# A change to a kernel

A Trainium2 kernel in raw Bass. Each change is traced through the code before it is run; then its result is given, and at the end why.

## The inputs

From the reference program:

~~~python
D_MODEL = 1024
BATCH = 1
SEQ = 512
DEPTH = 4
DEC_BATCH = 8
DEC_SEQ = 1
PAST_LEN = 1024
PAGE_SIZE = 128
N_MIXERS = 3
N_NSA = (DEPTH + 2) // 3
N_GDN = (DEPTH + 1) // 3
N_LRU = DEPTH // 3
NSA_DH = 64
NSA_HEADS = D_MODEL // NSA_DH
NSA_HPG = 4
NSA_KV = NSA_HEADS // NSA_HPG
NSA_Q = NSA_HEADS * NSA_DH
NSA_KVW = NSA_KV * NSA_DH
NSA_IN = NSA_Q + 6 * NSA_KVW + 3 * NSA_HEADS
ROT_DIM = NSA_DH // 4
ROPE_THETA = 500000.0
L_CMP = 32
L_SEL = 64
N_SEL = 16
WINDOW = 512
Q_BLOCK = 128
GDN_DK = 128
GDN_DV = 128
GDN_HEADS = D_MODEL // GDN_DV
GDN_QK = GDN_HEADS * GDN_DK
GDN_VW = GDN_HEADS * GDN_DV
GDN_CONV = 4
GDN_CONV_CH = 2 * GDN_QK + GDN_VW
GDN_IN = GDN_CONV_CH + GDN_VW + 2 * GDN_HEADS
GDN_CHUNK = 64
D_RNN = D_MODEL
LRU_BLOCKS = 8
LRU_BW = D_RNN // LRU_BLOCKS
LRU_CONV = 4
LRU_C = 8.0
D_FF = ((8 * D_MODEL // 3 + 127) // 128) * 128
FFN_CONV = 3
EPS = 1e-6
NEG = -1e30
FORCE = 1e4
kernel_name = 'nsa_gdn_rglru_hybrid_step'
~~~

The reference program's inputs, by name, type and shape:

~~~text
x_prompt: float32 [1, 512, 1024]
x_sample: float32 [8, 1, 1024]
cache_nsa_cmp: float32 [2, 80, 128, 2, 4, 64]
cache_nsa_sel: float32 [2, 80, 128, 2, 4, 64]
state_nsa_win: float32 [2, 8, 512, 2, 4, 64]
state_gdn_S: float32 [1, 8, 8, 128, 128]
state_gdn_conv: float32 [1, 8, 3, 3072]
state_lru_h: float32 [1, 8, 1024]
state_lru_conv: float32 [1, 8, 3, 1024]
state_ffn_conv: float32 [4, 8, 2, 5632]
page_table: int32 [8, 8]
norm_mix_g: float32 [4, 1024]
norm_ffn_g: float32 [4, 1024]
norm_final_g: float32 [1024]
nsa_w_in: float32 [2, 1024, 2608]
nsa_cmp_pe: float32 [2, 2, 32, 64]
nsa_cmp_w: float32 [2, 2, 32, 64, 64]
nsa_w_out: float32 [2, 1024, 1024]
gdn_w_in: float32 [1, 1024, 4112]
gdn_conv_w: float32 [1, 4, 3072]
gdn_A_log: float32 [1, 8]
gdn_dt_bias: float32 [1, 8]
gdn_norm_g: float32 [1, 128]
gdn_w_out: float32 [1, 1024, 1024]
lru_w_in: float32 [1, 1024, 2048]
lru_conv_w: float32 [1, 4, 1024]
lru_conv_b: float32 [1, 1024]
lru_w_ga: float32 [1, 8, 128, 128]
lru_b_ga: float32 [1, 1024]
lru_w_gx: float32 [1, 8, 128, 128]
lru_b_gx: float32 [1, 1024]
lru_lambda: float32 [1, 1024]
lru_w_out: float32 [1, 1024, 1024]
ffn_w_in: float32 [4, 1024, 5632]
ffn_conv_w: float32 [4, 3, 5632]
ffn_w_out: float32 [4, 2816, 1024]
~~~

## The kernel

This version passes the check below. Parts that the changes do not touch are left out, as marked.

~~~python
from contextlib import ExitStack
import concourse.bass as bass
from concourse import mybir
F32 = mybir.dt.float32
F32R = mybir.dt.float32r
BF16 = mybir.dt.bfloat16
I32 = mybir.dt.int32
ACT = mybir.ActivationFunctionType
ALU = mybir.AluOpType
AX = mybir.AxisListType.X
P = 128
D = 1024
# ... lines 13 to 21 left out
CH = 128
NCH = T // CH
HEADS = 16
# ... lines 25 to 27 left out
PCMP = T // 32
CONST_PARTS = [("ident", 128), ("ones", 128), ("neg_upper", 128), ("strict_t", 128), ("same16", 128),
               ("pair16", 128), ("pair32", 128), ("pair64", 128), ("causal", 128), ("rope_swap", 128),
# ... lines 31 to 60 left out
    def ps(self, name, shape, dt=F32):
# ... lines 62 to 67 left out
        self.g, self.ps, self.added = g, ps, added
# ... lines 69 to 133 left out
class Weights:
    def __init__(self, sc, cols, raws, slots, place=None):
        self.raws, self.slots, self.cols = raws, slots, cols
        if place:
            self.raw, self.hi, self.lo = place
        else:
            self.raw = sc.sb("w_raw", [P, raws, cols])
            self.hi = sc.sb("w_hi", [P, slots, cols], F32R)
            self.lo = sc.sb("w_lo", [P, slots, cols], F32R)
# ... lines 143 to 187 left out
    def load(self, sp, u, src, cols=None, parts=None):
# ... lines 189 to 191 left out
        if parts:
            raw = raw[:, 0:cols].rearrange("p (k c) -> p k c", k=parts)
# ... lines 194 to 214 left out
        ps = sc.ps("ps", [P, 2, 512])
# ... lines 216 to 274 left out
        ps = sc.ps("ps", [P, 2, 2, 2, 512])
# ... lines 276 to 508 left out
        self.g, self.ps, self.w, self.first = g, ps, w, first
# ... lines 510 to 529 left out
        mm = three_products(pe, lambda h: self.ps[:, 2 * (m % 3) + h, 0:H], self.w.hi[:, slot, part],
                            self.w.lo[:, slot, part], self.hi[:, kt], self.lo[:, kt], kt == 0, kt == KT - 1)
# ... lines 532 to 584 left out
def lru_stage(nc, d, o, g):
    with ExitStack() as ctx:
# ... lines 587 to 605 left out
        ps = sc.ps("ps", [P, 8, 512])
# ... lines 607 to 715 left out
        def _(dve):
# ... lines 717 to 733 left out
            def recur(n):
                s = n % 2
                bb, decay = root[:, s], a[:, s]
                dve.wait_ge(rooted, n + 1)
                own.did(dve.scalar_tensor_tensor(bb[:, :], decay[:, :], 1.0, bb[:, :], ALU.add, ALU.mult))
# ... lines 739 to 742 left out
                own.did(dve.tensor_tensor_scan(hs[:, n, 0:T], decay[:, 0:T], bb[:, 0:T], 0.0, ALU.mult, ALU.add))
                own.did(dve.tensor_tensor(hs[:, n, T:N], decay[:, T:N], h0[:, n, :], ALU.mult))
# ... lines 745 to 773 left out
GH = 8
GR = 40
def gdn_project(nc, d, o, g, v):
    with ExitStack() as ctx:
# ... lines 778 to 782 left out
        decay = sc.sb("decay", [GH, 1])
# ... lines 784 to 790 left out
        ps = sc.ps("ps", [P, 8, 512])
# ... lines 792 to 808 left out
        spread = sc.sem("spread")
# ... lines 810 to 833 left out
        def _(pe):
# ... lines 835 to 851 left out
            def spread_root(h, t):
# ... lines 853 to 857 left out
                mm.then_inc(spread, 1)
# ... lines 859 to 870 left out
            for c in range(NCH):
                mm = pe.transpose(ps[:, 4, GH * c:GH * c + GH], v.rows[0:GH, c * CH:(c + 1) * CH],
# ... lines 873 to 876 left out
        def _(act):
# ... lines 878 to 881 left out
            for h in range(GH):
                for t in range(3):
# ... lines 884 to 899 left out
                    if h == 0 and t == 1:
# ... lines 901 to 903 left out
                        act.activation(v.rows[32:GR, :].rearrange("p (h n) -> p h n", h=2), ps[32:GR, 6:8, 0:H],
# ... lines 905 to 921 left out
                if h:
                    act.wait_ge(spread, 2 * h)
                act.activation(rs[:, :], ps[:, 6, 0:H], ACT.Sqrt, bias=g.eps[:, 0:1]).then_inc(rooted, 1)
                if h == 0:
                    act.wait_ge(abs_done, 1)
                    act.activation(decay[:, :], heads_w[:, 0:1], ACT.Exp)
                    act.activation(soft[:, 1, :], soft[:, 1, :], ACT.Exp, scale=-1.0).then_inc(exp_done, 1)
        @block.vector
        def _(dve):
            own = Steps(dve, dve_own)
            dve.memset(pre[:, :, 0:3], 0.0)
            dve.memset(v.rows[:, :], 0.0).then_inc(zeroed, 1)
# ... lines 934 to 936 left out
            for i in range(2 * GH):
                k = i if i < GH else 32 + i - GH
                dve.tensor_copy(v.spread[:, i, :], g.ident[:, k:k + 1].to_broadcast([P, P]))
            dve.wait_ge(small_in, 80)
            dve.wait_ge(zeroed, 1)
            def taps(h, t):
                dve.wait_ge(copied, 4 * h + t + 1)
                x, u = pre[:, t, :], conv[:, t, :]
                for j in (2, 1, 0):
                    tap = taps_w[:, h, t, j:j + 1]
                    own.did(dve.scalar_tensor_tensor(u[:, 0:T], x[:, j:j + T], tap, u[:, 0:T], ALU.mult, ALU.add))
                    own.did(dve.scalar_tensor_tensor(u[:, T:N], state[:, h, t, j, :], tap, u[:, T:N],
                                                     ALU.mult, ALU.add))
                    own.settle()
                dve.tensor_copy(last[:, h, t, :], x[:, T:T + 11]).then_inc(convolved, 1)
            def scale(h, t):
                dve.wait_ge(spread, 2 * h + t + 1)
                x = qkv[t][:, h, :].rearrange("p (h n) -> p h n", h=2)
                dve.scalar_tensor_tensor(x, x, CH ** -0.5 if t == 0 else 1.0, ps[:, 6:8, 0:H], ALU.mult,
                                         ALU.mult).then_inc(scaled, 1)
            z, s, out = soft[:, 3, :], soft[:, 2, :], v.rows[0:GH, :]
            terms = [2.0 / k for k in range(17, 0, -2)]
            def grow(c):
                own.did(dve.scalar_tensor_tensor(out, out, c, z, ALU.add, ALU.mult))
                own.settle()
            def soften(h):
                if h == 0:
                    dve.wait_ge(ab_copied, 1)
                    dve.scalar_tensor_tensor(soft[:, 1, :], soft[:, 0, :], -1.0, soft[:, 0, :], ALU.mult,
                                             ALU.max).then_inc(abs_done, 1)
                if h == 1:
                    dve.wait_ge(exp_done, 1)
                    own.did(dve.tensor_scalar(z, soft[:, 1, :], 2.0, None, ALU.add))
                    own.settle()
                    own.did(dve.reciprocal(z, z))
                    own.settle()
                if h == 2:
                    own.did(dve.tensor_tensor(s, soft[:, 1, :], z, ALU.mult))
                    own.settle()
                    own.did(dve.tensor_tensor(z, s, s, ALU.mult))
                    own.settle()
                    own.did(dve.tensor_scalar(out, z, terms[0], None, ALU.mult))
                    own.settle()
                if h == 3:
                    grow(terms[1]), grow(terms[2]), grow(terms[3])
                if h == 4:
                    grow(terms[4]), grow(terms[5]), grow(terms[6])
                if h == 5:
                    grow(terms[7])
                    own.did(dve.scalar_tensor_tensor(out, out, terms[8], s, ALU.add, ALU.mult))
                    own.settle()
                    own.did(dve.scalar_tensor_tensor(soft[:, 1, :], soft[:, 0, :], 0.0, out, ALU.max, ALU.add))
                    own.settle()
                if h == 6:
                    own.did(dve.tensor_scalar(soft[:, 0, :], soft[:, 1, :], decay[:, 0:1], -1.0, ALU.mult, ALU.mult))
                    own.did(dve.memset(soft[:, 2, 0:CH], 1.0))
                    own.settle()
                    for c in range(NCH):
                        sl = slice(c * CH, (c + 1) * CH)
                        dve.tensor_tensor_scan(v.rows[0:GH, sl], soft[:, 2, 0:CH], soft[:, 0, sl], 0.0, ALU.mult, ALU.add)
                    dve.tensor_copy(v.rows[0:GH, T:N], soft[:, 0, T:N]).then_inc(cum_done, 1)
            def rest(at):
                if at + 2 < 4 * GH:
                    w.rest(dve, at + 2)
            for h in range(GH):
                rest(4 * h)
                taps(h, 0)
                rest(4 * h + 1)
                taps(h, 1)
                if h:
                    scale(h - 1, 0)
                rest(4 * h + 2)
                if h:
                    scale(h - 1, 1)
                taps(h, 2)
                rest(4 * h + 3)
                soften(h)
                dve.wait_ge(rooted, h + 1)
                dve.reciprocal(rs[:, :], rs[:, :]).then_inc(inverted, 1)
            scale(GH - 1, 0), scale(GH - 1, 1)
            dve.wait_ge(turned, 1)
# ... lines 1018 to 1031 stand in the diff
                 "full_t", "u", "rhs", "k_left")
        buf = {n: sc.sb(n, [P, 2, 4, CH]) for n in names}
        buf.update({n: sc.sb(n, [P, 2, 4, HALF]) for n in ("power", "power_t", "inv_t", "inv", "part", "mask0", "mask1")})
        packed = {n: sc.sb(f"{n}_packed", [P, HALF]) for n in ("ident", "strict_t", "same16", "pair16", "pair32")}
        state = sc.sb("state", [P, 2, 4, CH])
        ps = sc.ps("ps", [P, 2, 4, 4, CH])
        pe_did = [sc.sem(f"pe_did{x}") for x in range(2)]
        act_did = [sc.sem(f"act_did{x}") for x in range(2)]
        dve_did = [sc.sem(f"dve_did{x}") for x in range(2)]
        cleared = sc.sem("cleared")
        stored = sc.sem("stored")
        block = ctx.enter_context(nc.Block())
        def after(eng, who, x, step, c):
            sem, steps = {"pe": (pe_did, pe_steps), "act": (act_did, act_steps), "dve": (dve_did, dve_steps)}[who]
            if c or step:
                eng.wait_ge(sem[x], c * len(steps) + (steps.index(step) + 1 if step else 0))
        def chunk(t, x, c):
            return t[:, 4 * x:4 * x + 4, c * CH:(c + 1) * CH]
        def wide(col):
            return col.to_broadcast([P, 4, CH])
        def mask(name):
            return packed[name][:, :].rearrange("p (o c) -> p o c", o=1).to_broadcast([P, 4, HALF])
        low, high = slice(0, HALF), slice(HALF, P)
        @block.tensor
        def _(pe):
            pe.wait_ge(cleared, 1)
            def products(x, bank, lhs, rhs):
                for j in range(4):
                    mm = pe.matmul(ps[:, x, bank, j, :], lhs(j), rhs(j), start=True, stop=True)
                mm.then_inc(pe_did[x], 1)
            def turns(x, bank, src):
                for j in range(4):
                    mm = pe.transpose(ps[:, x, bank, j, :], src(j), g.ident)
                mm.then_inc(pe_did[x], 1)
            def half_products(x, bank, lhs, rhs):
                for j in range(4):
                    for half in (low, high):
                        mm = pe.matmul(ps[half, x, bank, j, low], lhs[half, x, j, :], rhs[half, x, j, :],
                                       start=True, stop=True)
                mm.then_inc(pe_did[x], 1)
            def half_turns(x, bank, src, halves):
                for j in range(4):
                    for half in halves:
                        mm = pe.matmul(ps[half, x, bank, j, low], src[half, x, j, low], g.ident[half, half], start=True, stop=True)
                return mm
# ... lines 1077 to 1101 stand in the diff
                            after(pe, "dve", x, "power", c)
                        else:
                            after(pe, "act", x, f"power_t{e - 1}", c)
                        half_products(x, 2, buf["power_t"], buf["power"])
                        if e < 2:
                            half_products(x, 3, buf["power"], buf["power_t"])
                    for x in range(2):
                        after(pe, "act", x, f"power{e}", c)
                        after(pe, "dve", x, "inv_t" if e == 0 else f"grown{e - 1}", c)
# ... lines 1111 to 1117 stand in the diff
                        after(pe, "act", x, f"inv{m}", c)
                        half_products(x, 1, buf["inv"], buf["part"])
                for x in range(2):
                    after(pe, "dve", x, "joined1", c)
                    for j in range(4):
                        mm = pe.matmul(ps[low, x, 2, j, low], buf["lower"][high, x, j, high], buf["full_t"][high, x, j, high],
                                       start=True, stop=True)
                    mm.then_inc(pe_did[x], 1)
                    half_turns(x, 3, buf["full_t"], (low,)).then_inc(pe_did[x], 1)
                for x in range(2):
                    after(pe, "act", x, "inv2", c)
                    for j in range(4):
                        mm = pe.matmul(ps[low, x, 1, j, low], buf["inv"][low, x, j, :], buf["part"][low, x, j, :],
# ... lines 1131 to 1136 stand in the diff
                for x in range(2):
                    after(pe, "dve", x, "rhs", c)
                    products(x, 2, lambda j: buf["full_t"][:, x, j, :], lambda j: buf["rhs"][:, x, j, :])
                    turns(x, 0, lambda j: v.k[:, 4 * x + j, cols])
                for x in range(2):
                    after(pe, "act", x, "u", c)
                    for j in range(4):
                        pe.matmul(ps[:, x, 3, j, :], state[:, x, j, :], buf["q_exp"][:, x, j, :], start=True, stop=False)
                        mm = pe.matmul(ps[:, x, 3, j, :], buf["u"][:, x, j, :], buf["attn"][:, x, j, :],
                                       start=False, stop=True)
                    mm.then_inc(pe_did[x], 1)
                    after(pe, "dve", x, "k_left", c)
                    products(x, 1, lambda j: buf["k_left"][:, x, j, :], lambda j: buf["u"][:, x, j, :])
        @block.scalar
        def _(act):
            def run(x, out, src, func=ACT.Copy):
# ... lines 1153 to 1159 stand in the diff
                    after(act, "dve", x, "decay", c)
                    run(x, buf["decay"][:, x], buf["decay"][:, x], ACT.Exp)
                for x in range(2):
                    after(act, "pe", x, "turn_l", c)
                    act.activation(buf["lower"][:, x, :, low], ps[:, x, 0, :, low], ACT.Copy)
                    run(x, buf["lower"][high, x, :, high], ps[high, x, 3, :, high])
                for e in range(3):
                    for x in range(2):
                        after(act, "pe", x, f"square_t{e}" if e < 2 else "square2", c)
                        run(x, buf["power"][:, x], ps[:, x, 2, :, low])
                        if e < 2:
                            run(x, buf["power_t"][:, x], ps[:, x, 3, :, low])
                for m in range(3):
                    for x in range(2):
                        after(act, "pe", x, f"pair{m}", c)
                        rows = low if m == 2 else slice(0, P)
                        run(x, buf["part"][rows, x], ps[rows, x, 2, :, low])
                        after(act, "pe", x, f"turn{m}", c)
                        run(x, buf["inv"][rows, x], ps[rows, x, 3, :, low])
                for x in range(2):
                    after(act, "pe", x, "turn_v", c)
                    run(x, buf["rhs"][:, x], ps[:, x, 0])
# ... lines 1182 to 1187 stand in the diff
                dve.tensor_tensor(out, a, b, op).then_inc(dve_did[x], 1)
            for name, t in packed.items():
                for half in (low, high):
                    dve.tensor_copy(t[half, :], const(g, name)[half, half])
            dve.memset(buf["full_t"][:].rearrange("p x j c -> p (x j c)"), 0.0)
            dve.memset(state[:], 0.0).then_inc(cleared, 1)
            dve.wait_ge(cleared, 1)
# ... lines 1195 to 1202 stand in the diff
                        ins = dve.scalar_tensor_tensor(buf["decay"][:, x, j, :], ps[:, x, 0, j, :], at,
# ... lines 1204 to 1220 stand in the diff
                    after(dve, "dve", x, "strict", c)
                    dve.scalar_tensor_tensor(buf["power_t"][:, x], buf["lower_t"][:, x, :, low], -1.0, mask("same16"),
                                             ALU.mult, ALU.mult).then_inc(dve_did[x], 1)
                for x in range(2):
# ... lines 1225 to 1240 stand in the diff
                for x in range(2):
                    after(dve, "pe", x, "join1", c)
                    dve.tensor_tensor(buf["full_t"][high, x, :, high], buf["inv_t"][high, x], ps[high, x, 1, :, low], ALU.subtract)
                    tt(x, buf["full_t"][low, x, :, low], buf["inv_t"][low, x], ps[low, x, 1, :, low], ALU.subtract)
                for x in range(2):
                    after(dve, "pe", x, "join2", c)
                    dve.tensor_scalar(buf["full_t"][low, x, :, high], ps[low, x, 1, :, low], -1.0, None, ALU.mult).then_inc(dve_did[x], 1)
                for x in range(2):
                    after(dve, "act", x, "v_tok", c)
                    after(dve, "pe", x, "k_state", c)
                    tt(x, buf["rhs"][:, x], buf["rhs"][:, x], ps[:, x, 1], ALU.subtract)
                for x in range(2):
                    after(dve, "pe", x, "turn_k", c)
# ... lines 1254 to 1260 stand in the diff
                    after(dve, "dve", x, "decay_s", c)
                    tt(x, state[:, x], state[:, x], ps[:, x, 1], ALU.add)
        @block.sync
        def _(sp):
            for x in range(2):
                after(sp, "dve", x, None, NCH)
            sp.dma_start(o["gdn_state_p"], state[:]).then_inc(stored, 16)
            sp.wait_ge(stored, 16)
SQ = 16
def gdn_samples(nc, d, o, g, v):
    with ExitStack() as ctx:
        sc = Scope(nc, ctx, "gdns")
        pairs = GH * B
        state = sc.sb("state", [P, pairs, P])
        kq = sc.sb("kq", [P, pairs, 2])
        qk = sc.sb("qk", [P, pairs])
        eg, beta, u, t1, t2, dot = [sc.sb(n, [P, pairs]) for n in ("exp_g", "beta", "u", "t1", "t2", "dot")]
        k_t = sc.sb("k_t", [P, P])
        u_t = sc.sb("u_t", [pairs, P])
        spread_u = sc.sb("spread_u", [P, 2, SQ, P])
        ps = sc.ps("ps", [P, 8, 512])
        zeroed = sc.sem("zeroed")
        states_in = [sc.sem(f"states_in{k}") for k in range(4)]
        packed = sc.sem("packed")
        spread = sc.sem("spread")
        read = sc.sem("read")
        applied = sc.sem("applied")
        act_done = sc.sem("act_done")
        solved = sc.sem("solved")
        turned = sc.sem("turned")
        turned_copied = sc.sem("turned_copied")
        masked = sc.sem("masked")
        outer = sc.sem("outer")
        updated = sc.sem("updated")
        dve_own = sc.sem("dve_own")
        stored = sc.sem("stored")
        block = ctx.enter_context(nc.Block())
        def cols(t):
            return t[:, :, T:N]
        def by_head(t):
            return t.rearrange("p (h b) -> p h b", b=B)
        @block.sync
        def _(sp):
            for k in range(4):
                sl = slice(k * SQ, (k + 1) * SQ)
                sp.dma_start(state[:, sl], d["gdn_state"][:, sl]).then_inc(states_in[k], 16)
            for k in range(4):
                sp.wait_ge(updated, k + 1)
                sp.dma_start(o["gdn_state_s"][:, k * SQ:(k + 1) * SQ, :], state[:, k * SQ:(k + 1) * SQ, :]).then_inc(stored, 16)
            sp.wait_ge(stored, 64)
        @block.gpsimd
        def _(pool):
            pool.memset(k_t[pairs:, :], 0.0)
            pool.memset(spread_u[pairs:].rearrange("p a b c -> p (a b c)"), 0.0).then_inc(zeroed, 1)
        @block.tensor
        def _(pe):
            for h in range(GH):
                pe.matmul(ps[:, 0, B * h:B * h + B], v.spread[:, h, :], v.rows[:, T:N], start=True, stop=True)
            for h in range(GH):
                mm = pe.matmul(ps[:, 1, B * h:B * h + B], v.spread[:, GH + h, :], v.rows[:, T:N], start=True, stop=True)
            mm.then_inc(spread, 1)
            pe.wait_ge(packed, 2)
            pe.matmul(ps[:, 2, 0:pairs], g.ones, qk[:, :], start=True, stop=True).then_inc(spread, 1)
            pe.transpose(ps[0:pairs, 3, 0:P], kq[:, :, 0], g.ident).then_inc(turned, 1)
            for i in range(pairs):
                if i % SQ == 0:
                    pe.wait_ge(states_in[i // SQ], 16)
                mm = pe.matmul(ps[:, 4, 2 * i:2 * i + 2], state[:, i, :], kq[:, i, :], start=True, stop=True)
            mm.then_inc(applied, 1)
            pe.wait_ge(solved, 1)
            pe.transpose(ps[0:pairs, 5, 0:P], u[:, :], g.ident).then_inc(turned, 1)
            pe.wait_ge(zeroed, 1)
            for k in range(4):
                pe.wait_ge(masked, k + 1)
                pe.wait_ge(turned_copied, 2)
                if k:
                    pe.wait_ge(updated, k)
                for n in range(4):
                    mm = pe.matmul(ps[:, n, :], k_t[:, :],
                                   spread_u[:, k % 2, 4 * n:4 * n + 4, :].rearrange("p a c -> p (a c)"),
# ... lines 1341 to 1343 left out
        def _(act):
            act.wait_ge(spread, 1)
# ... lines 1346 to 1352 left out
        def _(dve):
            own = Steps(dve, dve_own)
            dve.tensor_copy(kq[:, :, 0].rearrange("p (h b) -> p h b", b=B), cols(v.k))
            dve.tensor_copy(kq[:, :, 1].rearrange("p (h b) -> p h b", b=B), cols(v.q)).then_inc(packed, 1)
            dve.tensor_tensor(by_head(qk[:, :]), cols(v.k), cols(v.q), ALU.mult).then_inc(packed, 1)
            dve.wait_ge(act_done, 1)
            dve.wait_ge(spread, 2)
# ... lines 1360 to 1364 left out
            own.did(dve.tensor_tensor(by_head(t1[:, :]), cols(v.v), by_head(t1[:, :]), ALU.subtract))
# ... lines 1366 to 1370 left out
            own.did(dve.tensor_tensor(cols(v.y), by_head(dot[:, :]), by_head(t2[:, :]), ALU.add))
            dve.wait_ge(turned_copied, 2)
            def spread_rows(k):
# ... lines 1374 to 1376 left out
                rows = u_t[:, :].rearrange("p (o c) -> p o c", o=1).to_broadcast([pairs, SQ, P])
                dve.tensor_tensor(spread_u[0:pairs, k % 2], rows, at, ALU.mult).then_inc(masked, 1)
# ... lines 1379 to 1389 left out
def gdn_out(nc, d, o, g, v):
    with ExitStack() as ctx:
        sc = Scope(nc, ctx, "gdno")
        ps = sc.ps("ps", [P, 8, 512])
# ... lines 1394 to 1398 left out
        rows = sc.sb("rows", [P, N])
# ... lines 1400 to 1404 left out
        spread = sc.sem("spread")
# ... lines 1406 to 1412 left out
        def _(pe):
# ... lines 1414 to 1421 left out
            for h in range(GH):
                if h >= 3:
                    pe.wait_ge(scaled, h - 2)
                for u in range(2):
                    mm = pe.matmul(ps[:, 2 + 2 * (h % 3) + u, 0:H], v.spread[:, h, :], rows[:, u * H:(u + 1) * H],
                                   start=True, stop=True)
                mm.then_inc(spread, 1)
# ... lines 1429 to 1431 left out
        def _(act):
# ... lines 1433 to 1440 left out
            act.activation(rows[0:GH, :].rearrange("p (h n) -> p h n", h=2), ps[0:GH, 0:2, 0:H], ACT.Sqrt,
# ... lines 1442 to 1448 left out
        def _(dve):
            own = Steps(dve, dve_own)
            flat_rows = to_row[:].rearrange("p a b -> p (a b)")
            dve.memset(rows[:, :], 0.0).then_inc(made, 1)
# ... lines 1453 to 1457 left out
            dve.reciprocal(rows[0:GH, :], rows[0:GH, :]).then_inc(inverted, 1)
            for h in range(GH):
                dve.wait_ge(spread, h + 1)
# ... lines 1461 to 1471 left out
def gdn_stage(nc, d, o, g):
    with ExitStack() as ctx:
# ... lines 1474 to 1476 left out
        v.rows = sc.sb("rows", [P, N])
        v.cum_tok = sc.sb("cum_tok", [P, NCH, GH])
        v.spread = sc.sb("spread", [P, 2 * GH, P])
# ... lines 1480 to 1489 left out
VC = 280
def sample_queries(dve, out, q):
    for gp in range(2):
        rows = out[:, gp, :].rearrange("p (h x) -> p h x", h=2)[:, :, 0:P].rearrange("p h (l c) -> p h l c", c=32)
        for g2 in range(2):
            half = slice(64 * g2, 64 * g2 + 64)
            at = 8 * gp + 4 * g2
            ins = dve.tensor_copy(rows[half, :, :, at:at + 4],
# ... lines 1498 to 1518 left out
def nsa_base(nc, d, o, g, v, layer, j):
# ... lines 1520 to 1527 left out
    with ExitStack() as ctx:
# ... lines 1529 to 1538 left out
        ps = sc.ps("ps", [P, 8, 512])
# ... lines 1540 to 1557 left out
        v_tok = late(4 * P).rearrange("p (h n) -> p h n", h=2)
# ... lines 1559 to 1665 left out
        def _(pe):
            made = 0
            def compress_to(limit):
                nonlocal made
                for x in range(made, limit):
# ... lines 1671 to 1674 left out
                    elif l == 0:
# ... lines 1676 to 1678 left out
                    cols = 64 if n else 40
                    for kv in range(2):
                        for g2 in range(2):
                            rows = slice(64 * g2, 64 * g2 + 64)
                            to = 64 * (g2 if kv == 0 else 1 - g2)
                            mm = pe.matmul(ps[to:to + 64, 6 + g2, 0:cols], w_cmp[rows, kv, l, :], views[rows, kv, l],
# ... lines 1685 to 1689 left out
            for u in range(2, 16):
# ... lines 1691 to 1693 left out
                for kt in range(KT):
                    cols = slice(kt * P, (kt + 1) * P)
                    mm = three_products(pe, lambda h: ps[:, 2 * (u % 3) + h, 0:H], w.hi[:, u % 2, cols], w.lo[:, u % 2, cols],
# ... lines 1697 to 1703 left out
            def v_step(p, kt):
# ... lines 1705 to 1709 left out
                cols = slice(k * VC, (k + 1) * VC)
                w_hi, w_lo = w.hi[:, u % 2, cols], w.lo[:, u % 2, cols]
                for tt in range(5):
                    if kt == 0:
                        pe.wait_ge(*((copied, 16) if p == 0 else (v_copied, tt + 1)))
                    at = kt * N + tt * P
                    x = slice(at, at + P)
                    out = ps[:, tt, 0:VC]
# ... lines 1718 to 1775 left out
            def s_values():
# ... lines 1777 to 1779 left out
                for bh in range(2):
                    mm = pe.matmul(ps[:, 6, 0:256], prob_t[:, bh, :], v_tok[:, bh, :], start=(bh == 0), stop=(bh == 1))
# ... lines 1782 to 1810 left out
        def _(act):
# ... lines 1812 to 1853 left out
            def v_copies(p):
# ... lines 1855 to 1857 left out
                for tt in range(5):
                    rows = slice(0, P if tt < 4 else B)
                    src = ps[rows, tt, 0:VC]
                    if p == 0:
                        act.activation(v.vtn[rows, tt, VC:512], src[:, 0:512 - VC], ACT.Copy)
                        gates = v.gate[:, tt, :] if tt < 4 else v.gate_new[0:B, :]
                        ins = act.activation(gates, src[:, 512 - VC:VC], ACT.Sigmoid)
                    else:
                        ins = act.activation(v.vtn[rows, tt, 0:VC], src, ACT.Copy)
# ... lines 1867 to 1894 left out
            act.activation(v_tok[:, :, :].rearrange("p h (a g n) -> p (h a) g n", a=2, g=2),
# ... lines 1896 to 1906 left out
        def _(dve):
# ... lines 1908 to 1948 left out
            rows = g.ident.rearrange("p (l h c) -> p l h c", h=2, c=16)
            own.did(dve.tensor_reduce(by_sample(v.mine[:, :]), rows, AX, ALU.add))
# ... lines 1951 to 1959 left out
            mask = g.cmp_mask.rearrange("p (i o c) -> p i o c", o=1, c=PCMP).to_broadcast([P, NCH, HEADS, PCMP])
            w.rest(dve, 18)
            for m in range(2):
                dve.wait_ge(c_token, m + 1)
                dve.tensor_tensor(pc[:, 2 * m:2 * m + 2], ps[:, 5, :].rearrange("p (i h c) -> p i h c", i=2, c=PCMP),
                                  mask[:, 2 * m:2 * m + 2], ALU.add).then_inc(c_masked, 1)
# ... lines 1966 to 2031 left out
def nsa_attend(nc, d, o, g, v, j):
# ... lines 2033 to 2035 left out
    with ExitStack() as ctx:
# ... lines 2037 to 2055 left out
        ps = sc.ps("ps", [P, 8, 512])
# ... lines 2057 to 2086 left out
        def sample_rows(y):
            rows = ps[:, 7, 0:P].rearrange("p (l h a g j) -> p h g a j l", l=4, h=2, a=2, g=2)
            for h in range(2):
                for g2 in range(2):
                    half = slice(64 * g2, 64 * g2 + 64)
                    yield (half, y[half, :, T + 4 * h:T + 4 * h + 4].rearrange("p (a j) l -> p a j l", a=2),
                           rows[half, h, g2])
# ... lines 2094 to 2315 left out
        def _(dve):
# ... lines 2317 to 2349 left out
            def rest(u):
                i, t = units[u]
                dve.wait_ge(out_hi, u + 1)
                cols = slice(i * P, (i + 1) * P)
                dve.tensor_tensor(y_lo[:, t, cols], ps[:, 6, 0:P], v.y_hi[:, t, cols],
# ... lines 2355 to 2489 left out
def trunk_program(nc, d, o):
    with ExitStack() as ctx:
# ... lines 2492 to 2504 left out
        g.ident, g.ones, g.neg_upper, g.strict_t, g.same16, g.pair16, g.pair32, g.pair64 = [
            const(g, n) for n in ("ident", "ones", "neg_upper", "strict_t", "same16", "pair16", "pair32", "pair64")]
# ... lines 2507 to 2509 left out
        for layer in range(4):
            if layer % 3 == 0:
                nsa_stage(nc, d, o, g, layer)
            elif layer % 3 == 1:
# ... lines 2514 to 2518 left out
def constants():
# ... lines 2520 to 2532 left out
    parts = {
# ... lines 2534 to 2536 left out
        "same16": blocks(16) * 1.0, "pair16": (blocks(32) & ~blocks(16)) * 1.0,
        "pair32": (blocks(64) & ~blocks(32)) * 1.0, "pair64": (~blocks(64)) * 1.0,
# ... lines 2539 to 2562 left out
def weight_tiles(w, cols):
    import numpy as np
    k, m = w.shape
    return np.ascontiguousarray(w.reshape(k // P, P, m // cols, cols).transpose(2, 1, 0, 3))
def lay_out(i):
# ... lines 2568 to 2608 left out
    cols = np.concatenate([order] + [kv0 + 256 * k + np.arange(256) for k in (0, 1, 2, 4)])
    wf = w[:, :, cols].reshape(2, KT, P, 8, 2, P)
# ... lines 2611 to 2686 left out
~~~

## The check

Each version is built for the chip and then run in the instruction-level simulator with its race detector on. The run must end, and the outputs must be finite and agree with the reference within bounds. A version can fail by a data race, a semaphore race, a deadlock, NaN or inf, wrong values, a read of memory that it has not written, or a refusal by the build. The simulator fills memory that was never written with NaN and refuses most reads of bytes that still belong to an earlier tile.

## Change 1, to the kernel above

~~~diff
--- before.py
+++ after.py
@@ -1018,14 +1018,13 @@
             dve.tensor_copy(v.cum_tok[:, :, :], ps[:, 4, 0:NCH * GH].rearrange("p (c h) -> p c h", c=NCH))
 HALF = CH // 2
 def gdn_chunks(nc, d, o, g, v):
-    pe_steps = ["spread_g", "spread_b", "qk", "kk", "turn_l", "square0", "square_t0", "grow0", "square1", "square_t1",
+    pe_steps = ["spread_g", "spread_b", "kk", "turn_l", "qk", "square0", "square_t0", "grow0", "square1", "square_t1",
                 "grow1", "square2", "grow2", "pair0", "turn0", "join0", "pair1", "turn1", "join1", "pair2",
                 "turn2", "join2", "turn_v", "k_state", "solve", "turn_k", "out", "update"]
     act_steps = ["exp_g", "exp_decay", "lower", "power0", "power_t0", "power1", "power_t1", "power2", "paired0", "inv0",
-                 "paired1", "inv1", "paired2", "inv2", "v_tok", "u"]
-    dve_steps = ["k_beta", "v_beta", "decay", "q_exp", "k_exp", "attn", "lower_t", "strict", "power_t", "inv_t",
-                 "power", "grown0", "grown1", "grown2", "masks", "joined0", "joined1", "joined2",
-                 "rhs", "k_left", "store_o", "decay_s", "add_s"]
+                 "paired1", "inv1", "paired2", "inv2", "v_tok", "u", "store_o"]
+    dve_steps = ["k_beta", "decay", "lower_t", "strict", "power_t", "inv_t", "v_beta", "power", "masks", "grown0", "q_exp",
+                 "grown1", "k_exp", "grown2", "attn", "joined0", "joined1", "joined2", "rhs", "k_left", "decay_s", "add_s"]
     with ExitStack() as ctx:
         sc = Scope(nc, ctx, "gdnc")
         names = ("exp_g", "decay", "k_beta", "q_exp", "k_exp", "v_beta", "lower_t", "attn", "lower",
@@ -1077,25 +1076,29 @@
             for c in range(NCH):
                 cols = slice(c * CH, (c + 1) * CH)
                 for x in range(2):
-                    after(pe, "dve", x, None, c)
-                    after(pe, "act", x, None, c)
+                    if c:
+                        after(pe, "dve", x, "k_left", c - 1)
+                        after(pe, "act", x, "u", c - 1)
                     products(x, 0, lambda j: v.spread[:, 4 * x + j, :], lambda j: v.rows[:, cols])
-                    products(x, 1, lambda j: v.spread[:, GH + 4 * x + j, :], lambda j: v.rows[:, cols])
-                for x in range(2):
-                    products(x, 3, lambda j: v.k[:, 4 * x + j, cols], lambda j: v.q[:, 4 * x + j, cols])
+                    products(x, 2, lambda j: v.spread[:, GH + 4 * x + j, :], lambda j: v.rows[:, cols])
                 for x in range(2):
                     after(pe, "dve", x, "k_beta", c)
                     for j in range(4):
-                        pe.matmul(ps[low, x, 2, j, :], v.k[:, 4 * x + j, c * CH:c * CH + HALF], buf["k_beta"][:, x, j, :], start=True, stop=True)
-                        mm = pe.matmul(ps[high, x, 2, j, low], v.k[:, 4 * x + j, c * CH + HALF:(c + 1) * CH], buf["k_beta"][:, x, j, high],
+                        pe.matmul(ps[low, x, 1, j, :], v.k[:, 4 * x + j, c * CH:c * CH + HALF], buf["k_beta"][:, x, j, :], start=True, stop=True)
+                        mm = pe.matmul(ps[high, x, 1, j, low], v.k[:, 4 * x + j, c * CH + HALF:(c + 1) * CH], buf["k_beta"][:, x, j, high],
                                        start=True, stop=True)
                     mm.then_inc(pe_did[x], 1)
                 for x in range(2):
                     after(pe, "dve", x, "strict", c)
+                    if c:
+                        after(pe, "act", x, "store_o", c - 1)
                     half_turns(x, 0, buf["lower_t"], (low, high))
                     for j in range(4):
                         mm = pe.matmul(ps[high, x, 3, j, high], buf["lower_t"][low, x, j, high], g.ident[low, low], start=True, stop=True)
                     mm.then_inc(pe_did[x], 1)
+                for x in range(2):
+                    after(pe, "act", x, "lower", c)
+                    products(x, 0, lambda j: v.k[:, 4 * x + j, cols], lambda j: v.q[:, 4 * x + j, cols])
                 for e in range(3):
                     for x in range(2):
                         if e == 0:
@@ -1111,7 +1114,7 @@
                         half_products(x, 1, buf["power"], buf["inv_t"])
                 for m in range(2):
                     for x in range(2):
-                        after(pe, "dve", x, "masks" if m == 0 else "joined0", c)
+                        after(pe, "dve", x, "grown2" if m == 0 else "joined0", c)
                         half_products(x, 2, buf[f"mask{m}"], buf["inv_t"])
                         half_turns(x, 3, buf["inv_t"], (low, high)).then_inc(pe_did[x], 1)
                     for x in range(2):
@@ -1131,6 +1134,7 @@
                                        start=True, stop=True)
                     mm.then_inc(pe_did[x], 1)
                 for x in range(2):
+                    after(pe, "dve", x, "attn", c)
                     turns(x, 0, lambda j: buf["v_beta"][:, x, j, :])
                     after(pe, "dve", x, "joined2", c)
                     products(x, 1, lambda j: buf["k_exp"][:, x, j, :], lambda j: state[:, x, j, :])
@@ -1153,7 +1157,8 @@
                 act.activation(out, src, func).then_inc(act_did[x], 1)
             for c in range(NCH):
                 for x in range(2):
-                    after(act, "dve", x, None, c)
+                    if c:
+                        after(act, "dve", x, "decay_s", c - 1)
                     after(act, "pe", x, "spread_g", c)
                     run(x, buf["exp_g"][:, x], ps[:, x, 0], ACT.Exp)
                 for x in range(2):
@@ -1182,6 +1187,9 @@
                 for x in range(2):
                     after(act, "pe", x, "solve", c)
                     run(x, buf["u"][:, x], ps[:, x, 2])
+                for x in range(2):
+                    after(act, "pe", x, "out", c)
+                    run(x, chunk(v.y, x, c), ps[:, x, 3])
         @block.vector
         def _(dve):
             def tt(x, out, a, b, op=ALU.mult):
@@ -1195,8 +1203,7 @@
             for c in range(NCH):
                 for x in range(2):
                     after(dve, "pe", x, "spread_b", c)
-                    tt(x, buf["k_beta"][:, x], chunk(v.k, x, c), ps[:, x, 1])
-                    tt(x, buf["v_beta"][:, x], chunk(v.v, x, c), ps[:, x, 1])
+                    tt(x, buf["k_beta"][:, x], chunk(v.k, x, c), ps[:, x, 2])
                     after(dve, "act", x, "exp_g", c)
                     for j in range(4):
                         at = v.cum_tok[:, c, 4 * x + j:4 * x + j + 1]
@@ -1204,17 +1211,10 @@
                                                        g.neg_upper, ALU.subtract, ALU.add)
                     ins.then_inc(dve_did[x], 1)
                 for x in range(2):
-                    tt(x, buf["q_exp"][:, x], chunk(v.q, x, c), buf["exp_g"][:, x])
-                    after(dve, "dve", x, "k_beta", c)
-                    tt(x, buf["k_exp"][:, x], buf["k_beta"][:, x], buf["exp_g"][:, x])
-                for x in range(2):
                     after(dve, "act", x, "exp_decay", c)
-                    after(dve, "pe", x, "qk", c)
-                    tt(x, buf["attn"][:, x], ps[:, x, 3], buf["decay"][:, x])
                     after(dve, "pe", x, "kk", c)
-                    dve.tensor_tensor(buf["lower_t"][high, x, :, low], ps[high, x, 2, :, low], buf["decay"][high, x, :, high], ALU.mult)
-                    tt(x, buf["lower_t"][low, x], ps[low, x, 2], buf["decay"][low, x])
-                for x in range(2):
+                    dve.tensor_tensor(buf["lower_t"][high, x, :, low], ps[high, x, 1, :, low], buf["decay"][high, x, :, high], ALU.mult)
+                    tt(x, buf["lower_t"][low, x], ps[low, x, 1], buf["decay"][low, x])
                     after(dve, "dve", x, "lower_t", c)
                     tt(x, buf["lower_t"][:, x, :, low], buf["lower_t"][:, x, :, low], mask("strict_t"))
                 for x in range(2):
@@ -1225,16 +1225,25 @@
                     after(dve, "dve", x, "power_t", c)
                     tt(x, buf["inv_t"][:, x], buf["power_t"][:, x], mask("ident"), ALU.add)
                 for x in range(2):
+                    tt(x, buf["v_beta"][:, x], chunk(v.v, x, c), ps[:, x, 2])
                     after(dve, "act", x, "lower", c)
                     dve.scalar_tensor_tensor(buf["power"][:, x], buf["lower"][:, x, :, low], -1.0, mask("same16"),
                                              ALU.mult, ALU.mult).then_inc(dve_did[x], 1)
+                for x in range(2):
+                    dve.tensor_tensor(buf["mask0"][:, x], buf["lower"][:, x, :, low], mask("pair16"), ALU.mult)
+                    tt(x, buf["mask1"][:, x], buf["lower"][:, x, :, low], mask("pair32"))
                 for e in range(3):
                     for x in range(2):
                         after(dve, "pe", x, f"grow{e}", c)
                         tt(x, buf["inv_t"][:, x], buf["inv_t"][:, x], ps[:, x, 1, :, low], ALU.add)
-                for x in range(2):
-                    dve.tensor_tensor(buf["mask0"][:, x], buf["lower"][:, x, :, low], mask("pair16"), ALU.mult)
-                    tt(x, buf["mask1"][:, x], buf["lower"][:, x, :, low], mask("pair32"))
+                    for x in range(2):
+                        if e == 0:
+                            tt(x, buf["q_exp"][:, x], chunk(v.q, x, c), buf["exp_g"][:, x])
+                        elif e == 1:
+                            tt(x, buf["k_exp"][:, x], buf["k_beta"][:, x], buf["exp_g"][:, x])
+                        else:
+                            after(dve, "pe", x, "qk", c)
+                            tt(x, buf["attn"][:, x], ps[:, x, 0], buf["decay"][:, x])
                 for x in range(2):
                     after(dve, "pe", x, "join0", c)
                     tt(x, buf["inv_t"][:, x], buf["inv_t"][:, x], ps[:, x, 1, :, low], ALU.subtract)
@@ -1254,7 +1263,6 @@
                     tt(x, buf["k_left"][:, x], ps[:, x, 0], wide(buf["decay"][:, x, :, CH - 1:CH]))
                 for x in range(2):
                     after(dve, "pe", x, "out", c)
-                    dve.tensor_copy(chunk(v.y, x, c), ps[:, x, 3]).then_inc(dve_did[x], 1)
                     tt(x, state[:, x], state[:, x], wide(buf["exp_g"][:, x, :, CH - 1:CH]))
                 for x in range(2):
                     after(dve, "pe", x, "update", c)
~~~

### Trace

1. Hunks in order.
 - Step lists: `qk` moves after `turn_l`; `store_o` moves from `dve_steps` to `act_steps`; `dve_steps` is reordered.
 - PE start: the None waits become `k_left` and `u` of c-1. `spread_b` goes to bank 2, kk to bank 1, and qk to bank 0 after ACT `lower`. `turn_l` gains a `store_o` wait.
 - PE joins: m=0 waits `grown2` instead of `masks`.
 - PE `turn_v`: gains a wait on `attn`.
 - ACT: `exp_g` waits `decay_s` of c-1, and a new copy of bank 3 goes into `v.y`.
 - DVE: `k_beta` and `v_beta` read bank 2, `lower_t` reads bank 1, and `attn` reads bank 0. `v_beta`, `q_exp`, `k_exp` and `attn` move later, the masks move ahead of the grown steps, and the `v.y` copy is gone.

2. Do the names match the increments? PE per x: spread_g, spread_b, kk, turn_l, qk, three squares with grows, pair/turn/join 0 and 1, pair2, turn2, join2, turn_v, k_state, solve, turn_k, out, update. That is the list, 28 names. ACT: exp_g, exp_decay, lower, power0, power_t0, power1, power_t1, power2, three paired/inv pairs, v_tok, u, store_o = 17. DVE: k_beta, decay, lower_t, strict, power_t, inv_t, v_beta, power, masks, then grown0, q_exp, grown1, k_exp, grown2, attn, then joined0 to joined2, rhs, k_left, decay_s, add_s = 22. The second `for x` sits inside `for e` beside the first, so grown0 precedes q_exp for each x. The counts agree. At c=1, `k_left` of chunk 0 is value 20, and `store_o` of chunk 0 is value 17.

3. Bank 0 over a chunk. spread_g at c=1 overwrites turn_k of c=0, whose reader `k_left` has been waited for. ACT exp_g reads it, then DVE decay reads it after `after(dve, "act", x, "exp_g", c)`. turn_l overwrites it after `strict`, which follows decay in the DVE queue. ACT copies it in `lower`; qk overwrites it only after `after(pe, "act", x, "lower", c)`. The first of the two lower activations has no increment, but ScalarE is strict FIFO and the second carries the count. DVE attn waits `qk`; turn_v waits `attn`; ACT v_tok reads turn_v; turn_k waits `rhs`, which waited for v_tok. No two engines meet there.

4. Bank 1. Could kk at c=1 hit add_s of c=0 reading update? PE waits `k_beta` of c=1, value 23, behind add_s at 22 on the same queue. lower_t reads kk, and grow0 waits `inv_t`, which is later. join0 waits ACT inv0, which follows turn0, which PE issued after `grown2`, so the last grow read is over. k_state waits `joined2`, update waits `k_left`, and rhs comes before that. Ordered.

5. Bank 2. spread_b at c=1 follows ACT `u` of c=0, the reader of solve. k_beta and the delayed v_beta read it; square0 waits `power`, value 8, and v_beta is value 7. Between them PE writes only banks 1, 0 and 3 of this x. square2 waits power_t1; pair0 waits grown2, hence grow2, hence ACT power2. Solve follows rhs, whose v_tok wait stands after paired2.

6. Bank 3. Out of c=0 is now read by ACT store_o. The next writer is turn_l at c=1, writing rows `high`, columns `high`, and it waits `store_o` of c-1. ACT lower reads that piece, and square_t0 waits DVE `power`, which waited for ACT lower. Out itself waits `u`, after inv2. At c=0 the missing wait is harmless, since nothing in this block has touched the bank.

7. Is `exp_g` overwritten early? Its readers are q_exp, k_exp and decay_s on DVE; ACT waits `decay_s` of c-1, the last. PE never reads it. `decay` is written by DVE after its own k_left and attn of c-1, then by ACT after `decay`; the ACT result is seen by DVE through `exp_decay`.

8. Moved SBUF writes. q_exp at c=1 overwrites what PE out of c=0 read; DVE waited `out` before decay_s. k_exp and v_beta have PE readers k_state and turn_v, both earlier in the PE queue. attn has reader out, likewise finished. mask0 and mask1 of c=1 overwrite inputs of pair0 and pair1 of c=0, long done.

9. Same-engine reads on DVE need a fence, as the Trainium skill's VectorE page warns that DRAIN does not make a read-after-write safe. k_exp reads k_beta and its explicit wait was removed. DVE has since waited `kk`, which PE issues after `k_beta`, so completion is carried through PE. strict still has `after(dve, "dve", x, "lower_t", c)`. Masks read ACT's `lower`, waited for both x in the preceding loop. grown0 reads inv_t: grow0 waited for `inv_t`, and DVE waited for grow0. Later grown steps follow the same route.

10. Are PE's operands covered? pair0 needs mask0 and inv_t: `grown2` is value 14, masks is 9. pair1 needs mask1, older still. turn_v needs v_beta, value 7. k_state needs k_exp, value 13, and state from add_s of c-1; `joined2` covers both. Out needs q_exp and attn, both below rhs, and u from ACT. Lower's overwrite by ACT at c=1 needs pair2 and masks of c=0 finished: turn_l of c=1 follows pair2 in the queue and waits strict.

11. Deadlock? Tail of c=0: rhs, then solve, turn_k, then ACT u and DVE k_left, then PE out and update, then ACT store_o and DVE decay_s, add_s. Head of c=1: PE spreads need only k_left and u; ACT exp_g needs decay_s; DVE k_beta needs spread_b. turn_l needs store_o, already ahead of ACT's exp_g in its queue. qk needs ACT lower, which needs turn_l only; DVE attn needs qk, issued before square0. No cycle appears on the middle or last chunk.

12. Is the `v.y` store safe? Its shape [P, 4, CH] matches bank 3, ScalarE may read PSUM, and Copy stands in every table set. The allocation of `v.y` is left out; even if it shared q, k or v, that chunk's readers precede out. The last store_o is awaited by no instruction in this block: SP waits for DVE only. Safety toward the next stage rests on the end of `nc.Block()`, which the printed lines and the Trainium skill do not describe.

13. Shapes are legal: kk's two matmuls keep their partitions and only the bank changes, each group is start and stop in one, and lower_t indexes the same halves. No new SBUF or PSUM space is taken.

14. Weighing: no fault is found inside the block. The riskiest new access is ACT's late read of bank 3 against turn_l of the next chunk, closed by `after(pe, "act", x, "store_o", c - 1)`. The remaining doubt is the last store at the block's end. The forecast is a pass.

Verdict before the run: it passes the check (chance of passing: 88 in 100).

### Result

The version passed the check. It also gave the right result on a Trainium2 chip.

## Why change 1 passed

A near version failed with a data race:

~~~text
RaceCondition: Single-core race (core 0)
WRITE(gdnc_inv_t_sb) without proper synchronization with prior op READ(gdnc_inv_t_sb) which is PE instruction #8835, but this WRITE is only synchronized with PE instructions through #8826.
Prior Instruction I-16076 :  PE Matmult wait:S[gdnc_dve_did0]>=9 out=[dt.float32@gdnc_ps_set+1024:[[4096, 64], [1, 64]]] in=[dt.float32@gdnc_inv_t_sb_set:[[512, 64], [1, 64]], dt.float32@gdnc_mask0_sb_set:[[512, 64], [1, 64]]] start_tensor_calc=True stop_tensor_calc=True tile_size=(64, 64) tile_position=(0, 0) 
[cut]
~~~

From that version to this one:

~~~diff
--- before.py
+++ after.py
@@ -1115,5 +1115,5 @@
                 for m in range(2):
                     for x in range(2):
-                        after(pe, "dve", x, "masks" if m == 0 else "joined0", c)
+                        after(pe, "dve", x, "grown2" if m == 0 else "joined0", c)
                         half_products(x, 2, buf[f"mask{m}"], buf["inv_t"])
                         half_turns(x, 3, buf["inv_t"], (low, high)).then_inc(pe_did[x], 1)
~~~

The easiest place to break was `inv_t` at the first join. The change moves `masks` ahead of the grown steps: in `dve_steps` it is value 9, while `grown2` is 14. The wait `"grown2" if m == 0 else "joined0"` holds `pair0` until `grown2`, the last in-place update of `inv_t` before the joins.

The near version waited for `masks`. Its message shows exactly that: the prior matmul has `wait:S[gdnc_dve_did0]>=9` and reads `inv_t` and `mask0`. The DVE write was synchronised only through PE #8826. Each `half_products` issues 8 matmuls, so the last `grow2` matmul of x=0, the 8 of x=1 and then the first of `pair0` put the reader at 8826 + 9 = 8835. The write is therefore very likely `grown2` of x=0, which waits only for `grow2`.

`pair0` could thus read `inv_t` before or during that update. Before the change `masks` came after `grown2` on the DVE, so the old wait implied both. The rule comes from the message and the code: a read and a write on two engines need a wait that orders them.

The trace in hindsight. The forecast was right. Step 10 holds the deciding check: "`grown2` is value 14, masks is 9". It counts the finished `inv_t` among the operands of `pair0`, so it does place the `grown2` write before the `pair0` read. It does not say that the moved `masks` name would no longer give that order. Step 14 ranks the bank 3 store as riskiest, while the near version failed at `inv_t`.

Recounted: 28 PE, 17 ACT and 22 DVE names, with `k_left` 20 and the next `k_beta` 23.

Step 12 rested on left-out lines for `v.y` and on the end of `nc.Block()`. The pass settles that doubt for the simulator, and the chip gave the right result.

To carry over. When a step is moved earlier in an engine's order, check each wait on its name for other work it used to imply, both results to be read and in-place writes to a buffer that the waiting engine reads.
